# A change to a kernel

A Trainium2 kernel in raw Bass. Each change is traced through the code before it is run; then its result is given, and at the end why.

## The inputs

From the reference program:

~~~python
D_MODEL = 1024
BATCH = 1
SEQ = 512
DEPTH = 2
DEC_BATCH = 8
DEC_SEQ = 16
PAST_LEN = 512
CHUNK = 64
Q_BLOCK = 128
ROPE_THETA = 10000.0
N_DIFF_HEADS = 8
DIFF_HEAD_DIM = 64
N_SWA_HEADS = 16
N_SWA_KV_HEADS = 2
SWA_GROUP = N_SWA_HEADS // N_SWA_KV_HEADS
SWA_HEAD_DIM = 64
SWA_WINDOW = 128
SWA_BAND = SWA_WINDOW // CHUNK
D_FF = 4 * D_MODEL
DIFF_Q = N_DIFF_HEADS * 2 * DIFF_HEAD_DIM
DIFF_K = N_DIFF_HEADS * 2 * DIFF_HEAD_DIM
DIFF_V = N_DIFF_HEADS * 2 * DIFF_HEAD_DIM
SWA_Q = N_SWA_HEADS * SWA_HEAD_DIM
SWA_KV = N_SWA_KV_HEADS * SWA_HEAD_DIM
SPLIT_POINTS = (DIFF_Q, DIFF_Q + DIFF_K, DIFF_Q + DIFF_K + DIFF_V,
                DIFF_Q + DIFF_K + DIFF_V + SWA_Q,
                DIFF_Q + DIFF_K + DIFF_V + SWA_Q + SWA_KV,
                DIFF_Q + DIFF_K + DIFF_V + SWA_Q + 2 * SWA_KV,
                DIFF_Q + DIFF_K + DIFF_V + SWA_Q + 2 * SWA_KV + D_MODEL)
D_IN = DIFF_Q + DIFF_K + DIFF_V + SWA_Q + 2 * SWA_KV + 2 * D_MODEL
LN_EPS = 1e-5
def setup_inputs(seed: int = 0) -> dict:
    key = jax.random.key(seed)
    ks = jax.random.split(key, 24)
    def nrm(k, shape, scale):
        return jax.random.normal(k, shape, jnp.float32) * scale
    return {
        'x_prompt': nrm(ks[0], (BATCH, SEQ, D_MODEL), 1.0),
        'x_sample': nrm(ks[1], (DEC_BATCH, DEC_SEQ, D_MODEL), 1.0),
        'cache_diff_k': nrm(ks[2], (DEPTH, DEC_BATCH, PAST_LEN, N_DIFF_HEADS, 2, DIFF_HEAD_DIM), 1.0),
        'cache_diff_v': nrm(ks[3], (DEPTH, DEC_BATCH, PAST_LEN, N_DIFF_HEADS, 2 * DIFF_HEAD_DIM), 1.0),
        'cache_swa_k': nrm(ks[4], (DEPTH, DEC_BATCH, SWA_WINDOW, N_SWA_KV_HEADS, SWA_HEAD_DIM), 1.0),
        'cache_swa_v': nrm(ks[5], (DEPTH, DEC_BATCH, SWA_WINDOW, N_SWA_KV_HEADS, SWA_HEAD_DIM), 1.0),
        'w_in': nrm(ks[6], (DEPTH, D_MODEL, D_IN), D_MODEL ** -0.5),
        'diff_lambda_q1': nrm(ks[7], (DEPTH, DIFF_HEAD_DIM), 0.1),
        'diff_lambda_k1': nrm(ks[8], (DEPTH, DIFF_HEAD_DIM), 0.1),
        'diff_lambda_q2': nrm(ks[9], (DEPTH, DIFF_HEAD_DIM), 0.1),
        'diff_lambda_k2': nrm(ks[10], (DEPTH, DIFF_HEAD_DIM), 0.1),
        'diff_subln_g': 1.0 + nrm(ks[11], (DEPTH, 2 * DIFF_HEAD_DIM), 0.02),
        'swa_sinks': nrm(ks[12], (DEPTH, N_SWA_HEADS), 0.5),
        'w_branch_a': nrm(ks[13], (DEPTH, DIFF_V, D_MODEL), DIFF_V ** -0.5),
        'w_branch_b': nrm(ks[14], (DEPTH, SWA_Q, D_MODEL), SWA_Q ** -0.5),
        'w_o': nrm(ks[15], (DEPTH, D_MODEL, D_MODEL), BETA * D_MODEL ** -0.5),
        'ln1_g': 1.0 + nrm(ks[16], (DEPTH, D_MODEL), 0.02),
        'ln1_b': nrm(ks[17], (DEPTH, D_MODEL), 0.02),
        'w_up': nrm(ks[18], (DEPTH, D_MODEL, D_FF), D_MODEL ** -0.5),
        'w_down': nrm(ks[19], (DEPTH, D_FF, D_MODEL), BETA * D_FF ** -0.5),
        'ln2_g': 1.0 + nrm(ks[20], (DEPTH, D_MODEL), 0.02),
        'ln2_b': nrm(ks[21], (DEPTH, D_MODEL), 0.02),
    }
def setup_inputs(seed=0):
    import zlib
    import numpy as np
    out = dict(_drawn_inputs(seed))
    spreads = {}
    factors = {'diff_lambda_q1': 2.87,
     'diff_lambda_k1': 24.814,
     'diff_lambda_q2': 8.0,
     'diff_lambda_k2': 5.448,
     'diff_subln_g': 8.0,
     'swa_sinks': 27.413}
    for name, (base, spread) in spreads.items():
        noise = np.random.default_rng([zlib.crc32(name.encode()), seed]).standard_normal(out[name].shape)
        drawn = base * np.exp(spread * noise) if base else spread * noise
        out[name] = __import__('jax').numpy.asarray(drawn.astype(out[name].dtype))
    for name, factor in factors.items():
        out[name] = (out[name] * factor).astype(out[name].dtype)
    return out
~~~

## The kernel

This version passes the check below. Parts that the changes do not touch are left out, as marked.

~~~python
from contextlib import ExitStack
import concourse.bass as bass
from concourse import mybir
F32 = mybir.dt.float32
F32R = mybir.dt.float32r
BF16 = mybir.dt.bfloat16
ALU = mybir.AluOpType
ACT = mybir.ActivationFunctionType
AX_X = mybir.AxisListType.X
P = 128
D = 1024
KT = D // P
SEQ = 512
DEC_B = 8
DEC_T = 16
ROWS = SEQ + DEC_B * DEC_T
RT = ROWS // P
DEPTH = 2
CHUNK = 64
PAST = 512
HEADS = 8
DH = 64
PAIRS = 8
HALF = ROWS // 2
# ... lines 25 to 31 stand in the diff
    return {0: PLAIN_PAIRS, BRANCH_B: PLAIN_B}.get(part, 0)
PAIR_ORDER = [(part, u) for part in (GATES, BRANCH, BRANCH_B, 0, 1, 2, 3)
              for u in range(first_pair(part), FF_PAIRS)]
LAYER_PAIRS = len(PAIR_ORDER)
LAYER_SUMMED = 3 * FF_PAIRS - PLAIN_B
UP_ORDER = [(part, u) for part in range(FF_PARTS) for u in range(first_pair(part), FF_PAIRS)]
LAYER_UPS = len(UP_ORDER)
BLOCK_PARTS = (1, 2)
PAIR_RING, BLOCK_RING = 4, 16
LAYER_RING = PAIR_RING * LAYER_UPS + BLOCK_RING * len(BLOCK_PARTS)
RING_SLOTS = 4
TAKES = 9
JOB_TRANSFERS = 8
SUMS_GATES, SUMS_A, SUMS_B, SUMS_FF = range(4)
KH = KT // 2
ALPHA = (2 * DEPTH) ** 0.25
EPS = 1e-5
QK_SCALE = DH ** -0.5
NEG = -1e30
V_CHUNKS, GATE_CHUNKS, HEAD_CHUNKS, BRANCH_CHUNKS, O_CHUNKS = 8, 8, 2 * HEADS, KT + 4, 8
EARLY_CHUNKS = 6
SWA_CHUNKS = 2 + PAIRS
FF_CHUNKS = 2 * PLAIN_PAIRS + 2 * 8
AT_HEAD_0 = 0
AT_V = AT_HEAD_0 + 2
AT_GATES = AT_V + V_CHUNKS
AT_HEADS = AT_GATES + GATE_CHUNKS - 2
AT_EARLY = AT_HEADS + HEAD_CHUNKS
AT_BRANCH_A = AT_EARLY + EARLY_CHUNKS
AT_SWA = AT_BRANCH_A + KT - 2
AT_BRANCH_B = AT_SWA + SWA_CHUNKS
AT_O = AT_BRANCH_B + BRANCH_CHUNKS
AT_FF = AT_O + O_CHUNKS
CHUNKS = AT_FF + FF_CHUNKS
RAW_SLOTS = 4
AT_RING = AT_FF + 2 * PLAIN_PAIRS
FIRST_RING = PAIR_RING * (FF_PAIRS - PLAIN_PAIRS)
LAYER_RAW = CHUNKS + LAYER_RING
ROPES = 2 * HEADS + 1 + PAIRS
WINDOW_ITEMS = (0, 1, 2, 3, 4, 5, "samples 0", 6, 7, "samples 1")
PRODUCT_OF = (1, 1, 2, 2, 3, 3, 4, 5, 5, 6)
PROBS_TAKEN = (0, 0, 1, 1, 2, 2, 3, 3, 4, 5)
PRODUCTS = PRODUCT_OF[-1]
ITEMS = len(WINDOW_ITEMS)
UNIT_FIRST = (3 * P, P, P, 0)
ROW_STEPS = RT + 1
X0_PIECES = KT + 1
WARM_UP = 8
GROUPS = 2 + 2 + 2 * 2
def raw_order():
    out = []
    for l in range(DEPTH):
        out += [("chunk", l * CHUNKS + c) for c in range(AT_RING)]
        out += [("ring", l * LAYER_RING + g) for g in range(FIRST_RING)]
        out += [("chunk", l * CHUNKS + c) for c in range(AT_RING, AT_RING + 8)]
        out += [("ring", l * LAYER_RING + g) for g in range(FIRST_RING, LAYER_RING)]
        out += [("chunk", l * CHUNKS + c) for c in range(AT_RING + 8, CHUNKS)]
    return out
def ring_pair(l, part, u):
    return l * LAYER_RING + PAIR_RING * UP_ORDER.index((part, u)) + BLOCK_RING * max(0, part - 1)
# ... lines 92 to 127 left out
def build(nc, x_rows, x_cols, k_cache, v_cache, swa_kc, swa_vc, swa_k_keep, swa_v_keep, weights, cols,
# ... lines 129 to 132 left out
    with ctx:
# ... lines 134 to 169 left out
        LAST_ROWS, NEXT = (2, 3, 0, 4), (5, 6)
        DOWN_FIRST = 7
        RING = (8, 7, 0, 1)
# ... lines 173 to 285 left out
        for o, slot, cols_of in ((4, 0, slice(0, BANK)), (5, 1, slice(0, BANK)), (6, 1, slice(BANK, D))):
            for his, los in ((part_hi, part_lo), (part_hi_b, part_lo_b)):
                his[o], los[o] = w_hi[slot][:, cols_of], w_lo[slot][:, cols_of]
# ... lines 289 to 341 left out
        chunk_done = [sem(f"chunk_done{s}") for s in range(2)]
# ... lines 343 to 416 left out
        def nth(l, at_chunk, i=0):
            return l * (CHUNKS // 2) + (at_chunk // 2 + i)
# ... lines 419 to 454 left out
        def down_at(l, part):
            return nth(l, AT_FF) + (PLAIN_PAIRS if part == 0 else PLAIN_PAIRS + 4)
# ... lines 457 to 627 left out
        def _(pe):
            mm = nc.tensor.matmul
            def feature_tile(s, n, hi, lo, which, part=None, between=None, slot=None, order=None):
                slot = s if slot is None else slot
# ... lines 632 to 635 left out
                for half, k in order:
# ... lines 637 to 640 left out
                    wh, wl = w_hi[slot][:, k * P:(k + 1) * P], w_lo[slot][:, k * P:(k + 1) * P]
# ... lines 642 to 644 left out
                    if k == KT - 1:
                        last.then_inc((chunk_half_done if half == 0 else chunk_done)[s], 1)
# ... lines 647 to 652 left out
            def combined_pair(q, n, sums=None, blocks=None, t_hi=t_hi, t_lo=t_lo, first_waits=None,
# ... lines 654 to 694 left out
                product(X2, 4, (t_hi[3], t_lo[3]), False).then_inc(chunk_done[0], 1)
# ... lines 696 to 700 left out
                product(X5, 6, (t_hi[4], t_lo[4]), False).then_inc(chunk_done[1], 1)
            def up_pair(l, part, u, sums=None, waits=None, renew=None):
# ... lines 703 to 707 left out
                def product(x, o, moving, first):
                    slot, c = RING[(g + o // 2) % RING_SLOTS], o % 2 * BANK
                    for k in range(KH):
                        wh, wl = [w[slot][:, c + k * P:c + (k + 1) * P] for w in (w_hi, w_lo)]
# ... lines 712 to 743 left out
            def block_down(l, part):
# ... lines 745 to 755 left out
                def operand(o, outs, start, ready):
                    for u in range(FF_PAIRS):
                        slot, c = RING[(g + 2 * o + u // 2) % RING_SLOTS], u % 2 * BANK
# ... lines 759 to 761 left out
                        wh, wl = [w[slot][:, c:c + BANK] for w in (w_hi, w_lo)]
# ... lines 763 to 794 left out
            def row_group(n, group, hi, lo, before_k=None, between=None, before_bank=None, banks=ROW_BANKS,
# ... lines 796 to 802 left out
                for k, r in steps:
# ... lines 804 to 809 left out
                    slot = LAST_ROWS[k // 2] if between is not None else s
                    if first_slot is not None and k < 2:
                        slot = first_slot
                    if between and (r, k) in between:
                        between[r, k]()
                    wh = w_hi[slot][:, k2 * BANK:(k2 + 1) * BANK]
                    wl = w_lo[slot][:, k2 * BANK:(k2 + 1) * BANK]
# ... lines 817 to 825 left out
                    if r == RT - 1:
                        last.then_inc((chunk_half_done if k2 == 0 else chunk_done)[s], 1)
# ... lines 828 to 1095 left out
            def first_tiles(l, which, n):
                group = l * GROUPS + 4 if which else l * GROUPS
                for half in range(2):
# ... lines 1099 to 1102 left out
                    feature_tile(0, n, xt_hi, xt_lo, 0, half, slot=NEXT[0],
# ... lines 1104 to 1108 left out
                    feature_tile(1, n, xt_hi, xt_lo, 1, half, slot=NEXT[1],
                                 between={(0, 4): lambda: x_transposes(l, which, 4, 0),
                                          (0, 6): lambda: x_transposes(l, which, 4, 1)})
            def first_products():
                for k in range(KT):
                    pe.wait_ge(x_lo_ready, k + (2 if k else 1))
                    for s in range(2):
# ... lines 1116 to 1120 left out
                        for half in range(2):
# ... lines 1122 to 1127 left out
                            if k == KT - 1:
                                last.then_inc((chunk_half_done if half == 0 else chunk_done)[s], 1)
# ... lines 1130 to 1133 left out
            for l in range(DEPTH):
# ... lines 1135 to 1220 left out
                        pe.wait_ge(c11_taken, q + 1)
                        pe.wait_ge(c21_taken, q + 1)
                for v in range(2):
                    row_group(nth(l, AT_O) + 2 * v, l * GROUPS + 2 + v, act_a[0], act_a[1],
                              lambda k: pe.wait_ge(mix_ready, l * KT + k + 1),
                              three_transposes(l, 1) if v else None, None if v else o_banks_free)
                def banks_free(part, r):
                    q = pair_number(l, part, FF_PAIRS - 1)
                    if r == 3:
                        pe.wait_ge(up_taken, 2 * q + 1)
                    elif r == RT - 1:
                        pe.wait_ge(up_taken, 2 * q + 2)
                first_tiles(l, 1, nth(l, AT_FF))
                for part in range(FF_PARTS):
                    if part == 0:
                        for u in range(1, PLAIN_PAIRS):
                            for s in range(2):
                                pe.wait_ge(relu_done[s], l * PLAIN_PAIRS + u)
                                feature_tile(s, nth(l, AT_FF) + u, xt_hi, xt_lo, s)
                    for u in range(first_pair(part), FF_PAIRS):
                        if part == 0 and u == PLAIN_PAIRS:
                            waits = {s: lambda s=s: pe.wait_ge(relu_done[s], (l + 1) * PLAIN_PAIRS) for s in range(2)}
                            up_pair(l, part, u, sums_before(l, SUMS_FF), waits,
                                    lambda: pe.wait_ge(x_lo_ready, tiles_before(l, 1) + ROW_STEPS))
                        elif u == 0 and part - 1 in BLOCK_PARTS:
                            d = block_at(l, part - 1)
                            up_pair(l, part, u, None, {0: lambda: pe.wait_ge(d_taken, TAKES * d + 4),
                                                       1: lambda: pe.wait_ge(d_taken, TAKES * d + 6)})
                        else:
                            up_pair(l, part, u)
                    def down(v, between=None):
                        row_group(down_at(l, part) + 2 * v, down_group(l, part) + v, act_a[0], act_a[1],
                                  lambda k: pe.wait_ge(h_ready, l * 32 + 8 * part + (k | 1) + 1), between,
                                  (lambda r: banks_free(part, r)) if v == 0 else None,
                                  first_slot=DOWN_FIRST if v == 0 else None)
                    if part in BLOCK_PARTS:
                        block_down(l, part)
                    elif part < FF_PARTS - 1:
                        for v in range(0, 2):
                            down(v)
                    else:
                        down(0)
                        down(1, three_transposes(l + 1, 0) if l < DEPTH - 1 else {})
        @block.scalar
        def _(act):
            fn = nc.scalar.activation
            def high(s, n, slot=None, skipped=0):
                j, loads = raw_of(s, n)
                act.wait_ge(raw_loaded[j], 16 * loads)
                if slot is None:
                    if skipped < 1 or n > skipped:
                        act.wait_ge(chunk_done[s], n - skipped)
                    slot = s
                fn(w_hi[slot][:], raw[:, j, :], ACT.Copy).then_inc(w_hi_made[s], 1)
            def ring_high(g):
                j, loads = raw_of_ring(g)
                act.wait_ge(raw_loaded[j], 16 * loads)
                if g >= RING_SLOTS:
                    act.wait_ge(ring_done, g - RING_SLOTS + 1)
                l, i = divmod(g, LAYER_RING)
                slot, c = i % RING_SLOTS, slice(0, ring_cols(g))
# ... lines 1282 to 1288 stand in the diff
            def down_high(l, part, s):
                g, n = ring_pair(l, part, FF_PAIRS - 1), down_at(l, part)
                act.wait_ge(ring_done, g + (2, 4)[s])
                high(s, n, (DOWN_FIRST, 1)[s])
            def last_groups_high(n, more):
                high(0, n + 1)
                high(0, n + 2, LAST_ROWS[0])
                high(1, n + 1)
                high(1, n + 2, LAST_ROWS[1])
                high(0, n + 3, skipped=1)
                high(1, n + 3, LAST_ROWS[3])
                if more:
                    for s in range(2):
                        high(s, n + 4, NEXT[s])
            def group_high(n):
                for s, i in ((0, 1), (1, 1), (0, 2), (1, 2)):
                    high(s, n + i)
            def swap_half(l, u, s, n, scale, half):
                act.wait_ge((chunk_half_done, chunk_done)[half][s], n + 1)
                act.wait_ge(rope_added, u)
                for a in range(0, P, DH):
                    for dst, src in ((a, a + DH // 2), (a + DH // 2, a)):
                        last = fn(rope_s[dst:dst + 32, half * HALF:(half + 1) * HALF],
                                  PS[src:src + 32, bank_of(0, half), 0:HALF], ACT.Copy, scale=scale)
                last.then_inc(rope_swapped, 1)
            def swap(l, u, s, n, scale, which=0):
                act.wait_ge(chunk_done[s], n + 1)
                act.wait_ge(rope_added, u)
                for a in range(0, P, DH):
                    for dst, src in ((a, a + DH // 2), (a + DH // 2, a)):
                        last = fn(halves(rope_s[dst:dst + 32, :]), pair(which)[src:src + 32], ACT.Copy,
                                  scale=scale)
                last.then_inc(rope_swapped, 2)
            def x_high(l, which, r):
                for step, (first, end) in zip(row_steps(r), row_parts(r)):
                    act.wait_ge(ln_t_ready, tiles_before(l, which) - X0_PIECES + step)
                    fn(xt_hi[:, first:end, r * P:(r + 1) * P], transposed_tile(r)[:, first:end], ACT.Copy)\
                        .then_inc(x_hi_ready, 1)
            def head_swap(l, h, is_k, half):
                swap_half(l, l * ROPES + 2 * h + is_k, is_k, nth(l, AT_HEADS) + h, 1.0 if is_k else QK_SCALE,
                          half)
            def pair_swap(l, j, half):
                swap_half(l, l * ROPES + (2 * HEADS + 1) + j, j % 2, nth(l, AT_SWA, 1 + j // 2), QK_SCALE, half)
            def load_keys(l, h, g):
                half = DEC_B // 2 * PAST
                act.dma_start(kc[:, 4 * g:4 * g + 4, :].rearrange("p b k -> p (b k)"),
                              k_cache[l, h, :, g * half:(g + 1) * half]).then_inc(kc_loaded[g], 16)
            def load_cache(kind, l, h):
                if kind == 0:
                    for g in range(2):
                        load_keys(l, h, g)
                else:
                    act.dma_start(vc[:].rearrange("p t n -> p (t n)"), v_cache[l, h]).then_inc(vc_loaded, 16)
            def unit_exps(l, h, i):
                n, w = 4 * (l * HEADS + h) + i, (i + 1) * P
                act.wait_ge(unit_max, n + (2 if i == 0 else 1))
                act.wait_ge(unit_probs, 4 * (l * HEADS + h) + max(0, i - 1))
                first = UNIT_FIRST[i]
                for m in range(2):
                    last = fn(u_p[i % 2][:, m, 0:w], PS[:, (m if i < 2 else 2 + m), first:first + w], ACT.Exp,
# ... lines 1349 to 1395 left out
            def gate_copy(l, f):
                s, i = gate_chunk(f)
                act.wait_ge(chunk_done[s], nth(l, AT_EARLY, i) + 1)
# ... lines 1399 to 1482 left out
            def before_branch_a(l):
# ... lines 1484 to 1497 left out
                act.wait_ge(chunk_done[1], nth(l, AT_EARLY, 2) + 1)
# ... lines 1499 to 1567 left out
            def gate_b_copy(l, f):
                s, i = gate_b_chunk(f)
                act.wait_ge(chunk_done[s], nth(l, AT_BRANCH_B, i) + 1)
# ... lines 1571 to 1600 left out
            def gates_b(l):
                for f in range(4):
# ... lines 1603 to 1605 left out
                    else:
                        s, i = gate_b_chunk(f)
                        act.wait_ge(chunk_done[s], nth(l, AT_BRANCH_B, i) + 1)
# ... lines 1609 to 1668 left out
            def tb_high(l, t):
                if t == 1:
                    act.wait_ge(chunk_done[1], nth(l, AT_BRANCH_B, 1) + 1)
# ... lines 1672 to 1698 left out
            def t_high(l, which, t):
                act.wait_ge(t_ready, sums_before(l, SUMS_FF if which else SUMS_GATES) + t)
                fn(t_hi[t][:], t_full[t][:], ACT.Copy).then_inc(t_hi_ready, 1)
# ... lines 1702 to 1704 left out
            def part_highs(l, part, u, products):
# ... lines 1706 to 1708 left out
                for o in products:
# ... lines 1710 to 1716 left out
                    elif o == 4:
                        act.wait_ge(chunk_done[0], n)
                    elif o == 6 or (o == 5 and u == first):
                        act.wait_ge(chunk_done[1], n)
                    elif u == first:
                        if last_up:
                            act.wait_ge(chunk_done[0], last_up)
# ... lines 1724 to 1732 left out
            def up_seed(l, part, u, i):
# ... lines 1734 to 1747 left out
                else:
                    act.wait_ge(chunk_done[0], n + 1)
# ... lines 1750 to 1763 left out
            def ff_seed(l, part, u, i):
                q, g = pair_number(l, part, u), ring_pair(l, part, u)
                act.wait_ge(up_done, 3 * q + i + 1)
                if i < 2:
                    if part == 0 and u == PLAIN_PAIRS:
# ... lines 1769 to 1802 left out
            def gate_half(l, u, odd, part=GATES):
# ... lines 1804 to 1807 left out
                if odd:
                    act.wait_ge(chunk_done[1], n + 1)
# ... lines 1810 to 1861 left out
            def up_tile(l, u, s):
                t = l * 2 * PLAIN_PAIRS + 2 * u + s
                tile = tmp2 if s else tmp1
                act.wait_ge(chunk_done[s], nth(l, AT_FF) + u + 1)
                if u:
                    act.wait_ge(h_ready, l * 32 + 2 * u + s - 1)
                fn(halves(tile[:]), pair(s), ACT.Relu).then_inc(relu_done[s], 1)
                if u + 1 < PLAIN_PAIRS:
                    high(s, nth(l, AT_FF, 1) + u)
                act.wait_ge(relu_done[s], l * PLAIN_PAIRS + u + 1)
                fn(act_a[0][:, 2 * u + s, :], tile[:], ACT.Square).then_inc(h_hi_ready, 1)
                act.wait_ge(h_hi_ready, t + 1)
                fn(tile[:], tile[:], ACT.Square).then_inc(sq_done, 1)
# ... lines 1875 to 1885 left out
            def next_high(l, part, u, i):
                if u < FF_PAIRS - 1 or part in BLOCK_PARTS:
                    ring_high(ring_pair(l, part, u) + PAIR_RING + i)
                elif i in (1, 3):
                    down_high(l, part, i // 2)
            def up_pair(l, part, u):
                last = u == FF_PAIRS - 1
                first = u == first_pair(part)
                begun = (part, u) == (0, PLAIN_PAIRS)
# ... lines 1895 to 1937 left out
            def block_down(l, part):
                g = ring_block(l, part)
                def highs(first, end):
                    for c in range(first, end):
                        ring_high(g + c)
# ... lines 1943 to 1982 left out
                act.wait_ge(raw_loaded[s], 16)
                first_high(s, KH, KT)
            for t in range(KH, KT):
                first_x_high(t)
            for l in range(DEPTH):
                if l:
                    act.wait_ge(input_rows, l * ROW_STEPS)
                    act.dma_start(x_all[l - 1].rearrange("(r p) d -> p r d", p=P), rows[:]).then_inc(y_stored, 16)
                for s in range(2):
                    high(s, nth(l, AT_V), skipped=1)
                if l == 0:
                    act.wait_ge(small_loaded, 16 * SMALL_LOADS)
                    act.wait_ge(lam_link, 2)
                    fn(lam2, lam2, ACT.Exp).then_inc(lam_exp, 1)
                for is_k in range(2):
                    swap(l, l * ROPES + is_k, is_k, nth(l, AT_HEAD_0),
                         1.0 if is_k else QK_SCALE, is_k)
                group_high(nth(l, AT_V))
                t_high(l, 0, 1)
                high(0, nth(l, AT_V, 3))
                t_high(l, 0, 2)
                t_high(l, 0, 3)
                high(1, nth(l, AT_V, 3))
                t_high(l, 0, 4)
                part_highs(l, GATES, 0, range(7))
                for u in range(FF_PAIRS):
                    gate_pair(l, u)
                act.preload_act_table_set("natural_log_exp_and_others")
                all_heads(act, l, head)
                last_head_end(l)
                before_branch_a(l)
                for u in range(FF_PAIRS):
                    branch_pair(l, u)
                act.preload_act_table_set("natural_log_exp_and_others")
                act.dma_start(s_k[:, :, :, 0:64].rearrange("p a b k -> p (a b) k"),
                              swa_kc[l].rearrange("p (a k) -> p a k", k=64)).then_inc(swa_cache_loaded, 16)
                act.dma_start(s_v[0:64].rearrange("p t n -> p (t n)"), swa_vc[l]).then_inc(swa_cache_loaded, 16)
                for kv in range(2):
                    for half in range(2):
                        d = slice(half * DH, (half + 1) * DH)
                        last = fn(sk_dup[d, kv, :], sk_t[kv * DH:(kv + 1) * DH, 0:SEQ], ACT.Copy)
                last.then_inc(swa_k_dup, 1)
                act.wait_ge(branch_taken, l * 16 + 8)
                act.dma_start(mix_a[:], a_t[:]).then_inc(mix_moved, 16)
                pair_swap(l, 0, 0)
                pair_swap(l, 0, 1)
                high(0, nth(l, AT_SWA, 2))
                act.wait_ge(swa_vt_ready, l + 1)
                fn(sv_rows[:].rearrange("p t n -> p (t n)"), flat[:, 0:7 * P], ACT.Copy)
                for x in range(2):
                    fn(s_v[DH:P, 4 * x:4 * x + 4, :],
                       flat[DH:P, (7 + x) * P:(8 + x) * P].unsqueeze(1).to_broadcast([DH, 4, P]), ACT.Copy)\
                        .then_inc(swa_v_ready, 1)
                pair_swap(l, 1, 0)
                pair_swap(l, 1, 1)
                window_attention(l)
                gates_b(l)
                act.preload_act_table_set("natural_log_exp_and_others")
                act.wait_ge(mix_ready, KT * (l + 1))
                load_norm(l, 0)
# ... lines 2043 to 2057 stand in the diff
                ff_fifth(l, 0, PLAIN_PAIRS)
                ring_high(g + 3)
                ff_seed(l, 0, PLAIN_PAIRS, 1)
                for part in range(FF_PARTS):
                    for u in range(first_pair(part), FF_PAIRS):
                        up_pair(l, part, u)
                    if part in BLOCK_PARTS:
                        block_down(l, part)
                    elif part < FF_PARTS - 1:
                        group_high(down_at(l, part))
                        for s in range(2):
                            high(s, down_at(l, part) + 3)
                        for i in range(PAIR_RING):
                            ring_high(ring_pair(l, part + 1, 0) + i)
                    else:
                        act.wait_ge(ring_done, ring_pair(l, part, FF_PAIRS - 1) + 1)
                        act.wait_ge(up_taken, 2 * (pair_number(l, part, FF_PAIRS - 1) + 1))
                        load_norm(l, 1)
                        last_groups_high(down_at(l, part), l < DEPTH - 1)
                normalise(l, 1)
            act.wait_ge(v_stored, 16 * DEPTH)
            act.wait_ge(swa_stored, 32 * DEPTH)
            for p in range(2):
                act.wait_ge(k_stored[p], 16 * DEPTH * HEADS // 2)
        @block.vector
        def _(dve):
            v = nc.vector
            def rotate(l, u, s, n, scale, adds, before_adds=None, which=0):
                dve.wait_ge(rope_added, u)
                dve.wait_ge(chunk_done[s], n + 1)
                dve.wait_ge(rope_swapped, 2 * u + 2)
                v.scalar_tensor_tensor(halves(rope_c[:]), pair(which), scale, halves(cos[:]),
                                       ALU.mult, ALU.mult).then_inc(rope_cos_done, 2)
                v.tensor_tensor(rope_s[:], rope_s[:], sin[:], ALU.mult).then_inc(rope_sin_done, 2)
                if before_adds:
                    before_adds()
                add_parts(u, adds)
            def turn(u, s, n, scale, half):
                if half == 0:
                    dve.wait_ge(rope_added, u)
                dve.wait_ge((chunk_half_done, chunk_done)[half][s], n + 1)
                dve.wait_ge(rope_swapped, 2 * u + half + 1)
                c = slice(half * HALF, (half + 1) * HALF)
                v.scalar_tensor_tensor(rope_c[:, c], PS[:, bank_of(0, half), 0:HALF], scale, cos[:, c],
                                       ALU.mult, ALU.mult).then_inc(rope_cos_done, 1)
                v.tensor_tensor(rope_s[:, c], rope_s[:, c], sin[:, c], ALU.mult).then_inc(rope_sin_done, 1)
            def add_parts(u, adds):
                dve.wait_ge(rope_cos_done, 2 * u + 2)
                dve.wait_ge(rope_sin_done, 2 * u + 2)
                for out, parts, cols_of in adds:
                    last = v.tensor_tensor(out, cols_of(rope_c[parts]), cols_of(rope_s[parts]), ALU.add)
                last.then_inc(rope_added, 1)
            LOW, HIGH = slice(0, DH), slice(DH, P)
            def low(s, n, slot=None):
                slot = s if slot is None else slot
                dve.wait_ge(w_hi_made[s], n + 1)
                v.tensor_tensor(w_lo[slot][:], raw[:, raw_of(s, n)[0], :], w_hi[slot][:].bitcast(F32), ALU.subtract)\
                    .then_inc(w_ready[s], 1)
            def ring_low(g):
                slot, c = RING[g % RING_SLOTS], slice(0, ring_cols(g))
                dve.wait_ge(ring_hi, g + 1)
                v.tensor_tensor(w_lo[slot][:, c], raw[:, raw_of_ring(g)[0], c], w_hi[slot][:, c].bitcast(F32),
                                ALU.subtract).then_inc(ring_ready, 1)
# ... lines 2121 to 2202 left out
            def head(l, h, p, first, more, uses):
# ... lines 2204 to 2236 left out
                low(0, nth(l, AT_HEADS, 2) + h)
# ... lines 2238 to 2247 left out
                low(1, nth(l, AT_HEADS, 2) + h)
            def last_head_end(l):
# ... lines 2250 to 2259 left out
                low(0, nth(l, AT_EARLY, 2))
# ... lines 2261 to 2264 left out
                low(1, nth(l, AT_EARLY, 2))
# ... lines 2266 to 2301 left out
            def branch_pair(l, u):
# ... lines 2303 to 2311 left out
                if last:
                    low(0, nth(l, AT_SWA, 1))
# ... lines 2314 to 2327 left out
                if last:
                    taken(l, u, 1)
                    low(1, nth(l, AT_SWA, 1))
# ... lines 2331 to 2371 left out
            def window_attention(l):
                for i in range(ITEMS):
# ... lines 2374 to 2379 left out
                    low(s, nth(l, AT_SWA, at_chunk))
# ... lines 2381 to 2397 left out
            def branch_b(l):
                s, i = gate_b_chunk(3)
                low(s, nth(l, AT_BRANCH_B, i + 1))
                b_sum(l, 1)
                plain_b(l, 0)
                low(0, nth(l, AT_BRANCH_B, 3))
# ... lines 2404 to 2406 left out
                low(1, nth(l, AT_BRANCH_B, 3))
# ... lines 2408 to 2440 left out
                low(0, nth(l, AT_O))
# ... lines 2442 to 2448 left out
                low(1, nth(l, AT_O))
# ... lines 2450 to 2452 left out
            def plain_b(l, f):
# ... lines 2454 to 2456 left out
                dve.wait_ge(chunk_done[s], nth(l, AT_BRANCH_B, i) + 1)
# ... lines 2458 to 2482 left out
            def b_sum(l, u):
# ... lines 2484 to 2488 left out
                elif u == 2:
                    dve.wait_ge(chunk_done[1], nth(l, AT_BRANCH_B, 1) + 1)
# ... lines 2491 to 2512 left out
            def take(group, n, r, out, residual=None, banks=ROW_BANKS):
                if r < RT - 1:
                    dve.wait_ge(row_acc_ready, group * (RT - 1) + r + 1)
                else:
                    dve.wait_ge(chunk_done[1], n)
# ... lines 2518 to 2525 left out
            def take_group(group, n, half, residual=None, banks=ROW_BANKS):
                low(0, n - 1)
                low(1, n - 1)
                low(0, n)
                for r in range(RT):
                    take(group, n, r, half_rows(half)(r), residual, banks)
                low(1, n)
            def take_last_but_one(group, n, residual, more, loaded=0):
                low(0, n + 1)
                low(0, n + 2, LAST_ROWS[0])
                low(1, n + 1)
                low(1, n + 2, LAST_ROWS[1])
                low(0, n + 3)
                low(1, n + 3, LAST_ROWS[3])
                if more:
                    for s in range(2):
                        low(s, n + 4, NEXT[s])
# ... lines 2543 to 2595 left out
            def x_sums(l, which, u):
                before = sums_before(l, SUMS_FF if which else SUMS_GATES)
                hi, lo = [[[quarter(t[:].bitcast(F32), k, r) for r in range(2)] for k in range(2)]
                          for t in (xt_hi, xt_lo)]
                full = [None] + [t_full[t][:] for t in range(1, 5)]
                b12, b22 = b12_full[:], b22_full[:]
                step = 12 * l + 8 * which
                if u == 1:
                    if l or which:
                        dve.wait_ge(x_lo_ready, tiles_before(l, which) + ROW_STEPS)
                    else:
                        dve.wait_ge(x_lo_ready, KT + 1)
                    if not which:
                        for s in range(2):
                            dve.wait_ge(chunk_done[s], nth(l, AT_HEAD_0) + 1)
                    v.tensor_tensor(b12, hi[0][1], lo[0][1], ALU.add).then_inc(t_step, 1)
                    dve.wait_ge(t_step, step + 1)
                    v.tensor_tensor(full[1], b12, hi[0][0], ALU.subtract).then_inc(t_step, 1)
                    dve.wait_ge(t_step, step + 2)
                    v.tensor_tensor(full[1], full[1], lo[0][0], ALU.subtract).then_inc(t_ready, 1)
                elif u == 2:
                    if which:
                        dve.wait_ge(chunk_done[1], nth(l, AT_FF) + 1)
                    v.tensor_tensor(b22, hi[1][1], lo[1][1], ALU.add).then_inc(t_step, 1)
                    dve.wait_ge(t_step, step + 3)
                    dve.wait_ge(t_ready, before + 1)
                    v.tensor_tensor(full[2], b22, full[1], ALU.subtract).then_inc(t_ready, 1)
                    v.tensor_tensor(full[3], b12 if which else b22, b22 if which else b12, ALU.subtract)\
                        .then_inc(t_ready, 1)
                elif u == 3:
                    dve.wait_ge(t_ready, before + 2)
                    v.tensor_tensor(full[4], hi[1][0], full[2], ALU.subtract).then_inc(t_step, 1)
                    dve.wait_ge(t_step, step + 4)
                    v.tensor_tensor(full[4], full[4], lo[1][0], ALU.add).then_inc(t_ready, 1)
            def x_sum_low(l, which, t):
                before = sums_before(l, SUMS_FF if which else SUMS_GATES)
                dve.wait_ge(t_hi_ready, before + t)
                dve.wait_ge(t_ready, before + (2, 4, 3, 4)[t - 1])
                v.tensor_tensor(t_lo[t][:], t_full[t][:], t_hi[t][:].bitcast(F32), ALU.subtract)\
                    .then_inc(t_lo_ready, 1)
# ... lines 2636 to 2672 left out
            def up_add(l, part, u, odd):
# ... lines 2674 to 2681 left out
                if odd:
                    dve.wait_ge(chunk_done[0], n + 1)
# ... lines 2684 to 2749 left out
            def block_down(l, part):
                g = ring_block(l, part)
                def lows(first, end):
                    for c in range(first, end):
                        ring_low(g + c)
# ... lines 2755 to 2785 left out
            def gate_pair(l, u):
# ... lines 2787 to 2794 left out
                if last:
                    low(0, nth(l, AT_HEADS, 1))
# ... lines 2797 to 2809 left out
                else:
                    low(1, nth(l, AT_HEADS, 1))
            def next_low(l, part, u, i):
                if u < FF_PAIRS - 1 or part in BLOCK_PARTS:
                    ring_low(ring_pair(l, part, u) + PAIR_RING + i)
                elif i in (1, 3):
                    low(i // 2, down_at(l, part), (DOWN_FIRST, 1)[i // 2])
# ... lines 2817 to 2894 left out
            for l in range(DEPTH):
                v.memset(z_all[:], 0.0).then_inc(z_zeroed, 1)
                for s in range(2):
                    low(s, nth(l, AT_V))
# ... lines 2899 to 2907 left out
                for s in range(2):
                    low(s, n + 1)
                x_sums(l, 0, 1)
                low(0, n + 2)
                for r in range(RT):
                    take(l * GROUPS, n + 2, r, half_rows(0)(r), None, V_BANKS)
                low(1, n + 2)
                x_sums(l, 0, 2)
                x_sum_low(l, 0, 1)
                low(0, n + 3)
                x_sums(l, 0, 3)
                low(1, n + 3)
                x_sum_low(l, 0, 2)
                x_sum_low(l, 0, 3)
                if l:
                    dve.wait_ge(input_rows, l * ROW_STEPS)
                first_pair_weights(l, GATES)
                x_sum_low(l, 0, 4)
                for r in range(RT):
                    take(l * GROUPS + 1, n + 4, r, half_rows(1)(r), None, V_BANKS)
                part_low(l, GATES, 0, 5)
                part_low(l, GATES, 0, 6)
                for u in range(FF_PAIRS):
                    gate_pair(l, u)
                all_heads(dve, l, head)
                last_head_end(l)
                dve.wait_ge(unit_pv, 3 * HEADS * (l + 1))
                dve.wait_ge(dec_ms_ready, HEADS * (l + 1))
                weight_sums(l, BRANCH, 0, 1)
                weight_sums(l, BRANCH, 0, 3)
                a_sum_low(l, 2)
                part_low(l, BRANCH, 0, 0)
                weight_sums(l, BRANCH, 0, 2)
                part_low(l, BRANCH, 0, 1)
                dve.wait_ge(gate_stored, 16 * 8 * (l + 1))
                rotate(l, l * ROPES + 2 * HEADS, 0, nth(l, AT_EARLY, 2), 1.0,
                       [(sk_t[:], slice(0, P), lambda t: t[:])])
                for o in (2, 3):
                    part_low(l, BRANCH, 0, o)
                weight_sums(l, BRANCH, 0, 4)
                a_sum_low(l, 3)
                part_low(l, BRANCH, 0, 4)
                a_sum_low(l, 4)
                part_low(l, BRANCH, 0, 5)
                part_low(l, BRANCH, 0, 6)
                for u in range(FF_PAIRS):
                    branch_pair(l, u)
                pair_turn(l, 0, 0)
                pair_turn(l, 0, 1)
                pair_adds(l, 0)
                low(0, nth(l, AT_SWA, 2))
                pair_turn(l, 1, 0)
                window_max(l, 0)
                pair_turn(l, 1, 1)
                pair_adds(l, 1)
                window_attention(l)
                branch_b(l)
                take_last_but_one(l * GROUPS + 2, nth(l, AT_O), ALPHA, True, l + 1)
                take_and_normalise(l, 0, l * GROUPS + 3, nth(l, AT_O) + 2, ALPHA)
                def up_tile_low(u, s):
                    t = 2 * u + s
                    dve.wait_ge(sq_done, l * 2 * PLAIN_PAIRS + t + 1)
                    v.tensor_tensor(act_a[1][:, t, :], (tmp2 if s else tmp1)[:], act_a[0][:, t, :].bitcast(F32),
# ... lines 2971 to 2992 stand in the diff
                    for u in range(first_pair(part), FF_PAIRS):
                        up_pair(l, part, u)
                    if part in BLOCK_PARTS:
                        block_down(l, part)
                    elif part < FF_PARTS - 1:
                        take_group(group, n + 2, 0, ALPHA)
                        for s in range(2):
                            low(s, n + 3)
                        for i in range(PAIR_RING - 1):
                            ring_low(ring_pair(l, part + 1, 0) + i)
                        for r in range(RT):
                            take(group + 1, n + 4, r, half_rows(1)(r), ALPHA)
                        ring_low(ring_pair(l, part + 1, 0) + PAIR_RING - 1)
                    else:
                        wait_apart(dve, d_taken, TAKES * len(BLOCK_PARTS) * (l + 1))
                        take_last_but_one(group, n, 1.0, l < DEPTH - 1)
                        take_and_normalise(l, 1, group + 1, n + 2, 1.0)
def stream(w_in, w_a, w_b, w_o, w_up, w_down):
    import numpy as np
    def feature_tiles(w, tiles):
        t = w.reshape(KT, P, -1, P).transpose(2, 1, 0, 3).reshape(-1, P, D)
        return [t[f] for f in tiles]
    def row_form(w):
        t = w.reshape(KT // 2, 2, P, 2, BANK).transpose(3, 0, 2, 1, 4).reshape(-1, P, D)
        return list(t)
    out = []
    for l in range(DEPTH):
        q, k, v = (w_in[l][:, i * D:(i + 1) * D] for i in range(3))
        rest = w_in[l][:, 3 * D:]
        sq, sk, sv = rest[:, 0:D], rest[:, D:D + P], rest[:, D + P:D + 2 * P]
        ga, gb = rest[:, D + 2 * P:2 * D + 2 * P], rest[:, 2 * D + 2 * P:]
        for h in range(HEADS):
            out += feature_tiles(q, [h]) + feature_tiles(k, [h])
            if h == 0:
                out += row_form(v)
                out += feature_tiles(ga, range(4, KT)) + feature_tiles(gb, range(4, KT))
        out += feature_tiles(ga, range(KH)) + feature_tiles(sk, [0]) + feature_tiles(sv, [0])
        out += feature_tiles(w_a[l], range(KT)) + feature_tiles(sq, range(PAIRS))
        out += feature_tiles(gb, range(4))
        out += feature_tiles(w_b[l], range(KT))
        out += row_form(w_o[l])
        out += feature_tiles(w_up[l], range(2 * PLAIN_PAIRS))
        for part in range(FF_PARTS):
            if part not in BLOCK_PARTS:
                out += row_form(w_down[l][part * D:(part + 1) * D])
    return np.ascontiguousarray(np.stack(out))
def blocks(w_up, w_down):
    import numpy as np
    up = w_up.reshape(DEPTH, 2, KH, P, FF_PARTS * FF_PAIRS, 2, P).transpose(0, 5, 1, 4, 3, 2, 6)
    up = up.reshape(DEPTH, 4, FF_PARTS * FF_PAIRS, P, BANK)
    tiles = [part * FF_PAIRS + u for part, u in UP_ORDER]
    first, count = BLOCK_PARTS[0], len(BLOCK_PARTS)
    down = w_down[:, first * D:(first + count) * D].reshape(DEPTH, count, 2, 2, 2, P, 2, BANK)
    down = down.transpose(0, 1, 4, 6, 2, 5, 3, 7).reshape(DEPTH, count, 4, 2, P, D)
    return np.ascontiguousarray(up[:, :, tiles]), np.ascontiguousarray(down)
def tables():
    import math
    import numpy as np
    half = DH // 2
    inv = (np.float32(10000.0) ** (-np.arange(half, dtype=np.float32) / np.float32(half))).astype(np.float32)
# ... lines 3053 to 3153 left out
~~~

## The check

Each version is built for the chip and then run in the instruction-level simulator with its race detector on. The run must end, and the outputs must be finite and agree with the reference within bounds. A version can fail by a data race, a semaphore race, a deadlock, NaN or inf, wrong values, a read of memory that it has not written, or a refusal by the build. The simulator fills memory that was never written with NaN and refuses most reads of bytes that still belong to an earlier tile.

## Change 1, to the kernel above

~~~diff
--- before.py
+++ after.py
@@ -25,7 +25,7 @@
 BANK = 512
 FF_PARTS = 4
 FF_PAIRS = KT // 2
-PLAIN_PAIRS = 2
+PLAIN_PAIRS = 1
 PLAIN_B = 2
 GATES, BRANCH, BRANCH_B = FF_PARTS, FF_PARTS + 1, FF_PARTS + 2
 def first_pair(part):
@@ -1282,7 +1282,7 @@
                 if i == 0:
                     act.wait_ge(ln_rows, ROW_STEPS * (l + 1))
                 if i < RING_SLOTS:
-                    act.wait_ge(chunk_done[slot // 3], nth(l, AT_FF) + (1 if slot < 2 else 2))
+                    act.wait_ge(chunk_done[slot // 3], nth(l, AT_FF) + 1)
                 elif FIRST_RING < i < FIRST_RING + RING_SLOTS:
                     act.wait_ge(chunk_done[slot // 3], down_at(l, 0) + (1 if slot == 1 else 4))
                 fn(w_hi[RING[slot]][:, c], raw[:, j, c], ACT.Copy).then_inc(ring_hi, 1)
@@ -2043,15 +2043,13 @@
                 last_groups_high(nth(l, AT_O), True)
                 normalise(l, 0)
                 g = ring_pair(l, 0, PLAIN_PAIRS)
+                t_high(l, 1, 1)
                 up_tile(l, 0, 0)
-                t_high(l, 1, 1)
-                up_tile(l, 0, 1)
-                ring_high(g)
                 t_high(l, 1, 2)
                 t_high(l, 1, 3)
-                up_tile(l, 1, 0)
+                ring_high(g)
+                up_tile(l, 0, 1)
                 ring_high(g + 1)
-                up_tile(l, 1, 1)
                 ff_seed(l, 0, PLAIN_PAIRS, 0)
                 ring_high(g + 2)
                 t_high(l, 1, 4)
@@ -2971,22 +2969,18 @@
                                     ALU.subtract).then_inc(h_ready, 1)
                 g = ring_pair(l, 0, PLAIN_PAIRS)
                 x_sums(l, 1, 1)
-                low(0, nth(l, AT_FF, 1))
+                x_sums(l, 1, 2)
+                x_sum_low(l, 1, 1)
                 up_tile_low(0, 0)
-                x_sums(l, 1, 2)
-                low(1, nth(l, AT_FF, 1))
+                x_sums(l, 1, 3)
+                ring_low(g)
                 up_tile_low(0, 1)
-                ring_low(g)
-                x_sum_low(l, 1, 1)
-                x_sums(l, 1, 3)
                 x_sum_low(l, 1, 2)
+                x_sum_low(l, 1, 3)
                 ring_low(g + 1)
-                x_sum_low(l, 1, 3)
-                up_tile_low(1, 0)
                 ring_low(g + 2)
                 x_sum_low(l, 1, 4)
                 ring_low(g + 3)
-                up_tile_low(1, 1)
                 wait_apart(dve, ln_rows, ROW_STEPS * (l + 1))
                 for part in range(FF_PARTS):
                     group, n = down_group(l, part), down_at(l, part)
~~~

### Trace

1. The hunks, in order.
 - `PLAIN_PAIRS` goes from 2 to 1. It feeds `first_pair`, `PAIR_ORDER`, `UP_ORDER`, `FF_CHUNKS`, `AT_RING`, `FIRST_RING`, `down_at` and `stream`.
 - `ring_high`: the first four ring entries all wait for `nth(l, AT_FF) + 1` on `chunk_done`.
 - ACT tail: `up_tile(l,1,*)` goes. `t_high(l,1,1)` moves ahead of `up_tile(l,0,0)`, and `ring_high(g)` ahead of `up_tile(l,0,1)`.
 - DVE tail: the two `low(..., nth(l, AT_FF, 1))` and `up_tile_low(1,*)` go. The x sums and lows move earlier.

2. Stream counts. AT_FF = 74, as 2+8+8-2+16+6+6+10+12+8. AT_RING = 76, FF_CHUNKS = 18, CHUNKS = 92 (was 94), still even, so `CHUNKS // 2` = 46 holds. UP_ORDER has 3+12 = 15 entries, and LAYER_RING = 60+32 = 92, a multiple of 4. `FIRST_RING` = 12. `raw_order` emits chunks 0..75, ring 0..11, chunks 76..83, ring 12..91, chunks 84..91. `stream` gives 2 up tiles plus 16 down tiles, equal to FF_CHUNKS. LAYER_RAW goes from 182 to 184; the old value was not a multiple of 4, so a layer was not required to start on raw slot 0.

3. Ring slots, `RING = (8, 7, 0, 1)`. Who last reads w slots 0 and 1 before ring entries 2 and 3? Formerly plain pair 1 did, hence +2. Now `range(1, PLAIN_PAIRS)` is empty on PE, and `first_tiles` reads slots 5 and 6. The w_o readers of 0 and 1 precede `first_tiles`, and the Trainium skill's TensorE page says matmuls complete in program order. `chunk_done[0]` or `[1]` at nth+1 therefore covers them. Keeping +2 would have waited on a down projection, so the edit is required.

4. Later ring entries: `FIRST_RING < i < FIRST_RING + RING_SLOTS` selects i = 13, 14, 15, slots 1, 2, 3. Their thresholds use `down_at(l,0)` = nth+1, plus 1 or 4. Part 0 holds four chunks per parity, so part 3 starts at nth+5, matching `PLAIN_PAIRS + 4`.

5. Removed highs and lows. `up_tile` calls `high` only if `u + 1 < PLAIN_PAIRS`: 1 < 1 is false. DVE drops exactly the two matching lows. The next use of `w_hi_made[s]` is `down_high` with n = nth+1, for which `low` waits n+1. One high per number, one low per number.

6. Plain tile counts. `relu_done[s]` rises once per layer; PE waits (l+1)*1. `t = l*2 + s` gives `h_hi_ready` waits 1, 2, then 3, 4. DVE waits `sq_done` l*2+t+1, the same values. `h_ready` keeps 8 tiles for part 0: 2 plain, then 3 pairs of 2, provided the up-pair body counts by u; those lines are left out.

7. Can the two tails deadlock? ACT: t1, tile(0,0), t2, t3, ring g, tile(0,1), ring g+1, seed 0, ring g+2, t4, fifth, ring g+3, seed 1. DVE: sums 1, sums 2, low t1, tile low 0, sums 3, ring g, tile low 1, low t2, low t3, ring g+1, g+2, low t4, g+3. Sums 1 waits on x_lo rows, already issued. Sums 2 waits `chunk_done[1]`, which PE reaches through `first_tiles` without these tails. t2 and t3 need `t_ready` +2 and +3, both from sums 2. Low t2 needs +4, from sums 3 earlier on DVE. t4 needs sums 3 too. Seed 0 waits for product 1; ring g, g+1 and lows t1 to t3 run on DVE without needing the seed. No cycle appears.

8. In-place values: does low t1 overwrite `t_full[1]` before sums 2 reads it? `(2, 4, 3, 4)[t - 1]` makes it wait `t_ready` +2, after `full[2]`. Low t2 waits +4, after `full[4]` where `full[2]` was read for the last time. Both waits survive the move.

9. `t_high(l,1,1)` formerly followed ACT's wait on `chunk_done[0]`. Now its only wait is `t_ready`; sums 1 needs row 4 of x, transposed during `feature_tile(1, half 0)`, while slot 5 still serves half 1. A fault needs `t_hi[1]` to share bytes with slot 5 or 6; the allocation is left out. Sums 1 itself already ran in that window. The printed lines show no shared bytes.

10. `ring_high(g)` before `up_tile(0,1)`: t2 before it on ACT implies sums 2, hence `chunk_done[1]` at nth+1, so the earlier ordering remains. `ln_rows` is still waited at i == 0.

11. PSUM: the first `up_pair` waits both relus at (l+1) and renews on `x_lo_ready`. Tiles 0 and 1 are out of the banks by then. PAIR_ORDER goes from 24 to 25 entries, odd; any use of q's parity is left out.

12. Nothing printed fails. The riskiest access is the early write of `t_hi[1]`, held by `t_ready` and otherwise resting on unseen allocation; the riskiest reuse, w slots 0 and 1, is closed by the `chunk_done` +1 wait and PE order. The forecast is a pass.

Verdict before the run: it passes the check (chance of passing: 70 in 100).

### Result

The version passed the check. It also gave the right result on a Trainium2 chip.

## Why change 1 passed

A near version deadlocked:

~~~text
DeadlockException: Deadlock detected!
simulate(): machine quiescent with 9 timeline(s) still parked — deadlock:
  Core 0: DVE waits for an instruction of its own.
  Core 0: DVE is stuck at I-23944 (TensorTensor, kernel.py:2632): t_ready (Sem223) is 13 and must be >= 14. DVE I-23951 (TensorTensor, kernel.py:2620) would add 1, but comes 4 instructions after this wait, on the same engine; 18 more instructions would add to it.
  Core 0: SP is stuck at I-392 (DMACopy, kernel.py:547): ring_ready (Sem244) is 1 and must be >= 2. DVE I-23956 (TensorTensor, kernel.py:2117) would add 1, but comes 7 instructions after I-23944, where DVE is stuck; 182 more instructions would add to it.
[cut]
~~~

From that version to this one:

~~~diff
--- before.py
+++ after.py
@@ -1283,5 +1283,5 @@
                     act.wait_ge(ln_rows, ROW_STEPS * (l + 1))
                 if i < RING_SLOTS:
-                    act.wait_ge(chunk_done[slot // 3], nth(l, AT_FF) + (1 if slot < 2 else 2))
+                    act.wait_ge(chunk_done[slot // 3], nth(l, AT_FF) + 1)
                 elif FIRST_RING < i < FIRST_RING + RING_SLOTS:
                     act.wait_ge(chunk_done[slot // 3], down_at(l, 0) + (1 if slot == 1 else 4))
@@ -2044,11 +2044,11 @@
                 normalise(l, 0)
                 g = ring_pair(l, 0, PLAIN_PAIRS)
+                t_high(l, 1, 1)
+                up_tile(l, 0, 0)
+                t_high(l, 1, 2)
+                t_high(l, 1, 3)
                 ring_high(g)
-                up_tile(l, 0, 0)
-                t_high(l, 1, 1)
                 up_tile(l, 0, 1)
-                t_high(l, 1, 2)
                 ring_high(g + 1)
-                t_high(l, 1, 3)
                 ff_seed(l, 0, PLAIN_PAIRS, 0)
                 ring_high(g + 2)
@@ -2970,13 +2970,13 @@
                 g = ring_pair(l, 0, PLAIN_PAIRS)
                 x_sums(l, 1, 1)
-                ring_low(g)
+                x_sums(l, 1, 2)
                 x_sum_low(l, 1, 1)
                 up_tile_low(0, 0)
-                x_sums(l, 1, 2)
+                x_sums(l, 1, 3)
+                ring_low(g)
                 up_tile_low(0, 1)
+                x_sum_low(l, 1, 2)
+                x_sum_low(l, 1, 3)
                 ring_low(g + 1)
-                x_sum_low(l, 1, 2)
-                x_sums(l, 1, 3)
-                x_sum_low(l, 1, 3)
                 ring_low(g + 2)
                 x_sum_low(l, 1, 4)
~~~

The easiest place to break is the new DVE order. `x_sum_low` waits for `t_ready` at `before + (2, 4, 3, 4)[t - 1]`, so low 1 needs the increment for `full[2]`, issued by `x_sums(l, 1, 2)`. Low 2 needs the fourth increment, issued by `x_sums(l, 1, 3)`. The rule comes from the code and the message: one in-order engine cannot pass a wait whose missing increment it issues itself later. Here both calls stand ahead of the lows that need them.

The near version put `x_sum_low(l, 1, 1)` before `x_sums(l, 1, 2)`. Its message shows DVE at I-23944 with `t_ready` 13, needing 14, while I-23951, later on DVE, would add 1. SP then starves for `ring_ready`, as `ring_low(g + 1)` lies behind I-23944. That version also had low 2 before `x_sums(l, 1, 3)`, a second self-wait, which the run did not reach.

The `ring_high` wait matters too. With one plain pair, `chunk_done` gets only +1 before the ring pairs; the next increment comes from the down projection, which needs those pairs. The old +2 for ring slots 2 and 3 would have closed a cycle; the near version still had it, but the printed message names only the DVE self-wait and what starves behind it, so no run shows this fault by itself. The +1 suffices because w slots 0 and 1 are last read by the w_o groups, which precede `first_tiles` on PE.

The trace in hindsight. The forecast was right. Step 7 decided it by ordering both tails against the `t_ready` thresholds; step 3 rightly found that +2 would wait on a down projection. One clause of step 8 is false: "`full[4]` where `full[2]` was read for the last time". `x_sum_low(l, 1, 2)` itself reads `t_full[2]` after that, so it is the last read only among the sums. Steps 6, 9 and 11 left doubts on omitted lines: the `h_ready` count, bytes shared by `t_hi[1]` with slot 5 or 6, and pair parity. The simulator pass settles these for the checker; the chip run separately gave the right result. Step 8's question of an overwrite also rests on an unseen allocation.

To carry over. When steps of one engine's sequence are reordered and a pipelined stage is shortened, write each wait's threshold beside the increment that meets it, and check that this increment is issued earlier on that engine or by work that does not depend on the wait.
